# A change to a kernel

A Trainium2 kernel in raw Bass. Each change is traced through the code before it is run; then its result is given, and at the end why.

## The inputs

From the reference program:

~~~python
D_MODEL = 1024
BATCH = 1
SEQ = 512
DEPTH = 1
PLE_DIM = 256
A_HEADS = 8
A_HEAD_DIM = 64
A_WIDTH = A_HEADS * A_HEAD_DIM
DILATED_PATTERNS = ((128, 1), (512, 4), (2048, 16))
ATT_BLOCK = 128
B_HEADS = 4
B_HEAD_DIM = 128
B_WIDTH = B_HEADS * B_HEAD_DIM
CONV_WIDTH = 4
DELTA_CHUNK = 64
MIX_WIDTH = A_WIDTH + B_WIDTH
IN_SIZES = (A_WIDTH, A_WIDTH, A_WIDTH, B_WIDTH, B_WIDTH, B_WIDTH, B_WIDTH, B_HEADS, B_HEADS)
IN_COLS = sum(IN_SIZES)
N_EXPERTS = 32
TOP_K = 4
D_EXPERT = D_MODEL
SWIGLU_LIMIT = 7.0
SWIGLU_ALPHA = 1.702
MOE_BLOCK = 128
LN_EPS = 1e-5
RMS_EPS = 1e-6
L2_EPS = 1e-6
DEEPNORM_ALPHA = (2.0 * DEPTH) ** 0.25
DEEPNORM_BETA = (8.0 * DEPTH) ** -0.25
kernel_name = "hymba_dilated_deltanet_moe_deepnorm"
~~~

The reference program's inputs, by name, type and shape:

~~~text
x: float32 [1, 512, 1024]
p: float32 [1, 1, 512, 256]
w_in: float32 [1, 1024, 3592]
conv_w: float32 [1, 4, 1536]
a_log: float32 [1, 4]
dt_bias: float32 [1, 4]
gnorm_w: float32 [1, 128]
w_out: float32 [1, 1024, 1024]
ln1_g: float32 [1, 1024]
ln1_b: float32 [1, 1024]
w_router: float32 [1, 1024, 32]
b_router: float32 [1, 32]
w_gate_up: float32 [1, 32, 1024, 2048]
b_gate_up: float32 [1, 32, 2048]
w_down: float32 [1, 32, 1024, 1024]
b_down: float32 [1, 32, 1024]
w_ple_gate: float32 [1, 1024, 1024]
b_ple_gate: float32 [1, 1024]
w_ple_proj: float32 [1, 256, 1024]
ln2_g: float32 [1, 1024]
ln2_b: float32 [1, 1024]
~~~

## The kernel

This version passes the check below. Parts that the changes do not touch are left out, as marked.

~~~python
import math
from contextlib import ExitStack
import numpy as np
import concourse.bass as bass
from concourse import mybir
F32 = mybir.dt.float32
F32R = mybir.dt.float32r
BF16 = mybir.dt.bfloat16
I32 = mybir.dt.int32
U32 = mybir.dt.uint32
ALU = mybir.AluOpType
ACT = mybir.ActivationFunctionType
AX = mybir.AxisListType
P = 128
SEQ = 512
D = 1024
NT = SEQ // P
KD = D // P
# ... lines 19 to 21 left out
NE = 32
TOPK = 4
FE = 1024
KF = FE // P
TW = 2 * FE
BLOCK_TILES = KD + KF // 2
# ... lines 28 to 33 left out
BLK = KD * 512
# ... lines 35 to 63 left out
    return c
def table_rows():
    t = np.zeros((P, NE * CAP // P * 4), np.int32)
    t[:, 0::4] = SKIP
    t[:, 1::4] = SKIP
    return t
def payload():
    t = np.zeros((P, NT, TOPK, 4), np.int32)
    for tt in range(NT):
        tok = tt * P + np.arange(P)
        t[:, tt, :, 0] = tok[:, None]
        t[:, tt, :, 1] = tok[:, None] * TOPK + np.arange(TOPK)
    return t.reshape(P, NT * TOPK * 4)
def hybrid_layer(nc, x, xT, pT, w_in, conv_w, a_log, dt_bias, gnorm_w, w_out, ln1_g, ln1_b,
                 w_router, b_router, w_gate_up, b_gate_up, w_down, b_down,
                 w_ple_gate, b_ple_gate, w_ple_proj, ln2_g, ln2_b, consts, table0, pay0, out):
    ctx = ExitStack()
    with ctx:
        def sb(name, shape, dt=F32):
            return ctx.enter_context(nc.sbuf_tensor(name, shape, dt))
        def sem(name):
            return ctx.enter_context(nc.semaphore(name))
        x1_rows = nc.dram_tensor("x1_rows", (SEQ, D), F32, kind="Internal").ap()
        x1_cols = nc.dram_tensor("x1_cols", (P, KD, SEQ), F32, kind="Internal").ap()
        y_rows = nc.dram_tensor("y_rows", (SEQ * TOPK, D), F32, kind="Internal").ap()
        table = nc.dram_tensor("dispatch_table", (NE * CAP, 4), I32, kind="Internal").ap()
        bias_parts = nc.dram_tensor("bias_parts", (NE, 3, 2 * FE), BF16, kind="Internal").ap()
        with nc.sbuf_tensor("W", [P, 3 * FE * KD], F32) as W:
            pass
        WR = sb("WR", [P, 3 * FE * KD], F32R)
        def w_in_view(ring, s):
            return ring[:, s * BLK:(s + 1) * BLK].rearrange("p (k n) -> p k n", k=KD)
        w_in_raw = [w_in_view(W, s) for s in range(SLOTS)]
        w_in_lo = [w_in_view(WR, s) for s in range(SLOTS)]
        w_in_hi = [w_in_view(WR, SLOTS + s) for s in range(2)]
        XTH = w_in_view(WR, SLOTS + 2)
        gu_tile = [W[:, k * 2 * FE:(k + 1) * 2 * FE] for k in range(KD)]
        dn_tile = [W[:, (2 * KD + k) * FE:(2 * KD + k + 1) * FE] for k in range(KF)]
        LT = W[:, 0:2048].rearrange("p (h n) -> p h n", h=HB)
        KB = W[:, 2048:4096].rearrange("p (h n) -> p h n", h=HB)
        KDEC = W[:, 4096:6144].rearrange("p (h n) -> p h n", h=HB)
        VB = W[:, 6144:8192].rearrange("p (h n) -> p h n", h=HB)
        AT = W[:, 8192:10240].rearrange("p (h n) -> p h n", h=HB)
# ... lines 107 to 114 stand in the diff
        S2 = sb("S2", [P, 3, SEQ])
        with ExitStack() as front:
            def sf(name, shape):
                return front.enter_context(nc.sbuf_tensor(name, shape, F32))
            with nc.sbuf_tensor("XA", [P, KD, SEQ], F32) as XA:
                pass
            XTL = front.enter_context(nc.sbuf_tensor("XTL", [P, KD, SEQ], F32R))
            MXA = sf("MXA", [P, 4, SEQ])
            PT = sf("PT", [P, 4, SEQ])
            DT = sf("DT", [P, 12, SEQ])
            VT = sf("VT", [P, NT, SEQ])
        w_hi = sb("w_hi", [P, 2, TW], F32R)
        w_lo = sb("w_lo", [P, 2, TW], F32R)
        xh, xl, ah, al = (sb(n, [P, KD, P], F32R) for n in ("xh", "xl", "ah", "al"))
        ET = sb("ET", [P, 4, FE])
        g_t, u_t, s_t, y_t = (ET[:, j, :] for j in range(4))
        MXB = XA[:, 0:4, :]
        ST = [XA[:, 4, :], XA[:, 5, :]]
        VN = XA[:, 6, :]
        YT = XA[:, 7, :]
        X1T = DT[:, 4:12, :]
# ... lines 136 to 144 stand in the diff
        ones = C[:, C_ONES:C_ONES + P]
        upper = C[:, C_UPPER:C_UPPER + P]
        negm = C[:, C_NEGM:C_NEGM + P]
        strict = C[:, C_STRICT:C_STRICT + P]
        w_ba = sb("w_ba", [P, KD, 2 * HB])
        w_ba_hi, w_ba_lo = (sb(n, [P, KD, 2 * HB], F32R) for n in ("w_ba_hi", "w_ba_lo"))
        cw = sb("cw", [P, 12, 4])
        na = sb("na", [P, HB])
        dtb = sb("dtb", [P, HB])
        nw = sb("nw", [P, P])
        w_rt = sb("w_rt", [P, KD, NE])
        b_rt = sb("b_rt", [NE, 1])
        logitT = DT[0:NE, 1, :]
        b_dn = XA[0:NE, 6:8, :].rearrange("p a n -> p (a n)")
        b_pg = (VT[0:1, 2, :], S2[0:1, 2, :])
        small = sb("small", [P, 512])
        cols = [small[:, j * 16:(j + 1) * 16] for j in range(32)]
        BA = small[:, 0:32]
        BAT = S2[0:2 * HB, 2, :]
        BETA, GG, GC, GL, EGC, EGL, EKD, BKE, XX, E1, SP1 = cols[2:13]
        nmax, den, rden = (small[:, 208 + 32 * j:240 + 32 * j] for j in range(3))
        MS, RSD = cols[19], cols[20]
        stat = small[:, 336:336 + 12]
        mv = small[:, 348:350]
        std = small[:, 350:354]
        rstd = small[:, 354:358]
        shift_by = small[:, 358:362]
        junk = sb("junk", [P, P])
        eps_l2, eps_rms, eps_ln, one_c = (sb(n, [P, 1]) for n in ("eps_l2", "eps_rms", "eps_ln", "one_c"))
        s_ple = (XA[:, 4:6, :], ET[:, 1, :].rearrange("p (a n) -> p a n", a=2))
        logit = sb("logit", [P, NT, NE])
        topv = sb("topv", [P, NT, 8])
        topi = sb("topi", [P, NT, 8], U32)
        topf = sb("topf", [P, NT, TOPK])
        gate = sb("gate", [P, NT, TOPK])
        gsum = sb("gsum", [P, NT, 1])
        memb = sb("memb", [P, NT, NE])
        onehot = S2[:, 2, :].rearrange("p (n e) -> p n e", e=NE)
        work = DT[:, 1, :].rearrange("p (n e) -> p n e", e=NE)
        rowf = sb("rowf", [P, NT * TOPK])
        rowi = sb("rowi", [P, NT * TOPK], U32)
        gmat = sb("gmat", [P, NT, NE])
# ... lines 187 to 201 left out
        ld_x0 = [sem(f"ld_x0_{q}") for q in range(4)]
        ld_w = [sem(f"ld_w{j}") for j in range(SLOTS)]
        def w_in_loads(blk):
            return 16 * (blk // SLOTS + (1 if blk % SLOTS else 0))
        ld_wout, ld_x, ld_ln, ld_ple = (sem(n) for n in ("ld_wout", "ld_x", "ld_ln", "ld_ple"))
        PLE_LOADS = (16 * 4, 16 * 8)
        st_bias, st_table, st_x1, ld_slots = (sem(n) for n in ("st_bias", "st_table", "st_x1", "ld_slots"))
        ld_gu = [sem(f"ld_gu{k}") for k in range(KD)]
        ld_dn = [sem(f"ld_dn{q}") for q in range(KF // 2)]
        ld_bias, ld_xslot, st_out = (sem(n) for n in ("ld_bias", "ld_xslot", "st_out"))
        ld_y = [[sem(f"ld_y{t}_{pair}") for pair in range(2)] for t in range(NT)]
        (split_done, x_hi, x_lo, wi_hi, wi_lo, proj_done, evac_done, conv_done, ba_split, ba_mm, ba_rows, ba_done, silu_done,
         sc_mm, sc_read, sc_exp, sc_max, p_norm, tr_mm, tr_evac, o_mm, o_evac,
         sq_done, nrm_mm, nrm_ln, nrm_rs, nrm_done, gates_f, gc_mm, gsc_done,
         dp_bc, dp_arg, dp_kb, dp_e, dp_dec, dp_decs, dp_la, dp_lt, dp_tr, dp_kdec, dp_kbvb, dp_qdec,
         dt_ready, dt_mm, dd_ready, inv_a, inv_t1, inv_b, w_mm, w_evac,
         st_zero, scan_v, scan_vn, scan_s, scan_st, scan_o, sq_sum, rms_done, y_norm, y_gated, yt_mm, mix_ready,
         mix_mm, mix_read, ln_mv, ln_std, x1_ready, xt_mm, xt_evac,
         rt_t, rt_biased, rt_mm, rt_memb, pos_mm, route_exp, route_e, gm_ready, gT_mm, gT_evac, extra_ready,
         ple_gmm, ple_mm, ple_sig, ple_read, rows_ready, tab_done,
         dch, ach) = (sem(n) for n in (
            "split_done x_hi x_lo wi_hi wi_lo proj_done evac_done conv_done ba_split ba_mm ba_rows ba_done silu_done "
            "sc_mm sc_read sc_exp sc_max p_norm tr_mm tr_evac o_mm o_evac "
            "sq_done nrm_mm nrm_ln nrm_rs nrm_done gates_f gc_mm gsc_done "
            "dp_bc dp_arg dp_kb dp_e dp_dec dp_decs dp_la dp_lt dp_tr dp_kdec dp_kbvb dp_qdec "
            "dt_ready dt_mm dd_ready inv_a inv_t1 inv_b w_mm w_evac "
            "st_zero scan_v scan_vn scan_s scan_st scan_o sq_sum rms_done y_norm y_gated yt_mm mix_ready "
            "mix_mm mix_read ln_mv ln_std x1_ready xt_mm xt_evac "
            "rt_t rt_biased rt_mm rt_memb pos_mm route_exp route_e gm_ready gT_mm gT_evac extra_ready "
            "ple_gmm ple_mm ple_sig ple_read rows_ready tab_done dch ach").split())
        (xg_zero, gathered, xgt_mm, xh_ready, xl_ready, hi_ready, lo_ready, hi_used, w_used, h_read, g_ready, sig_ready, m_ready,
         act_ready, at_mm, ah_ready, al_ready, y_evac, y_sent, dg_ready, gi_ready,
         fin_pair, fin_rstd, fin_scaled, fin_times, fin_done, pool_steps) = (sem(n) for n in (
            "xg_zero gathered xgt_mm xh_ready xl_ready hi_ready lo_ready hi_used w_used h_read g_ready sig_ready m_ready "
            "act_ready at_mm ah_ready al_ready y_evac y_sent dg_ready gi_ready "
            "fin_pair fin_rstd fin_scaled fin_times fin_done pool_steps").split())
        block = ctx.enter_context(nc.Block())
        w_in_k = w_in[0].rearrange("(k p) n -> p k n", p=P)
        w_out_k = w_out[0].rearrange("(k p) n -> p k n", p=P)
        w_pg_k = w_ple_gate[0].rearrange("(k p) n -> p k n", p=P)
        w_pj_k = w_ple_proj[0].rearrange("(k p) n -> p k n", p=P)
        gu_d = w_gate_up[0].rearrange("e (k p) n -> e k p n", p=P)
# ... lines 244 to 249 stand in the diff
            return i * BLOCK_TILES + KD + BLOCK_TILES - KF // 2
        DN_LAST = NE * BLOCK_TILES - KF // 2
        def extra_at(j):
            return j * BLOCK_TILES + NE * BLOCK_TILES
        QUARTERS = [slice(q, q + KD // 4) for q in range(0, KD, KD // 4)]
        HALVES = [slice(q, q + KD // 2) for q in range(0, KD, KD // 2)]
        def split_steps(blk):
            return 2 * (blk + 1) if blk else 0
        def bank_free(eng, g):
            if g >= 2:
                f = g - 2
                if f < 12:
                    eng.wait_ge(evac_done, f + 1)
                elif f < 24:
                    eng.wait_ge(conv_done, f - 11)
                else:
                    eng.wait_ge(evac_done, f - 11)
        @block.sync
        def _(sp):
            for part, loaded in zip(QUARTERS, ld_x0):
                sp.dma_start(XA[:, part, :], xT[:, part, :]).then_inc(loaded, 16)
                sp.dma_start(w_in_raw[0][:, part, :], w_in_k[:, part, 0:512]).then_inc(loaded, 16)
            sp.dma_start(w_in_raw[1], w_in_k[:, :, 512:1024]).then_inc(ld_w[1], 16)
            sp.dma_start(C[:, :], consts).then_inc(ld_c, 16)
            sp.dma_start(DT[0:NE, 0:4, :].rearrange("p a n -> p (a n)"), b_gate_up[0]).then_inc(ld_bgu, 16)
            sp.dma_start(w_in_raw[2], w_in_k[:, :, 1024:1536]).then_inc(ld_w[2], 16)
            sp.dma_start(w_ba[:, :, :], w_in_k[:, :, 3584:3592]).then_inc(ld_small, 16)
            sp.dma_start(cw[:, :, :], conv_w).then_inc(ld_small, 16)
            sp.dma_start(na[:, :], a_log.partition_broadcast(P)).then_inc(ld_small, 16)
            sp.dma_start(dtb[:, :], dt_bias.partition_broadcast(P)).then_inc(ld_small, 16)
            sp.dma_start(nw[:, :], gnorm_w.partition_broadcast(P)).then_inc(ld_small, 16)
            sp.dma_start(w_rt[:, :, :], w_router[0].rearrange("(k p) n -> p k n", p=P)).then_inc(ld_small, 16)
            sp.dma_start(b_rt[:, :], b_router.rearrange("o n -> n o")).then_inc(ld_small, 16)
            sp.dma_start(pay[:, :, :].rearrange("p n w -> p (n w)"), pay0).then_inc(ld_small, 16)
            sp.dma_start(table.rearrange("(p r) w -> p (r w)", p=P), table0).then_inc(st_table, 16)
            sp.wait_ge(split_done, 3)
            parts = DT[0:NE, 8:12, :].rearrange("p a n -> p (a n)").bitcast(BF16)
            sp.dma_start(bias_parts[:, 0, :], parts[:, 0:2 * FE]).then_inc(st_bias, 16)
            sp.dma_start(bias_parts[:, 1, :], parts[:, 2 * FE:4 * FE]).then_inc(st_bias, 16)
            low = DT[0:NE, 4:6, :].rearrange("p a n -> p (a n)").bitcast(BF16)
            sp.dma_start(bias_parts[:, 2, :], low[:, 0:2 * FE]).then_inc(st_bias, 16)
            for j in range(SLOTS, NBLK):
# ... lines 292 to 295 left out
            sp.dma_start(W[:, 16384:24576].rearrange("p (k n) -> p k n", k=KD), w_out_k).then_inc(ld_wout, 16)
# ... lines 297 to 302 left out
            sp.dma_start(LN[:, 0, :], ln1_g.partition_broadcast(P)).then_inc(ld_ln, 16)
            sp.dma_start(LN[:, 1, :], ln1_b.partition_broadcast(P)).then_inc(ld_ln, 16)
            sp.dma_start(S2[:, 0:2, :], pT).then_inc(ld_ple, 16)
            sp.dma_start(b_pg[0], b_ple_gate[:, 0:512]).then_inc(ld_ple, 16)
            sp.wait_ge(scan_o, NT)
            sp.dma_start(PG[0], w_pg_k[:, :, 0:512]).then_inc(ld_ple, 16)
            for k in range(6):
                sp.dma_start(gu_tile[k], gu_d[0, k]).then_inc(ld_gu[k], 16)
            sp.wait_ge(st_bias, 48)
            sp.dma_start(bias_t, bias_parts[0]).then_inc(ld_bias, 16)
            sp.wait_ge(x1_ready, 1)
            sp.dma_start(x1_rows[0:P, :], X1[:, 0, :]).then_inc(st_x1, 16)
            sp.wait_ge(mix_mm, NT)
            for q in range(KF // 2):
                sp.dma_start(dn_pair[q], dn_d[0, q]).then_inc(ld_dn[q], 16)
            sp.wait_ge(scan_vn, NT)
            sp.wait_ge(yt_mm, NT)
            sp.dma_start(b_dn, b_down[0]).then_inc(ld_wout, 16)
            for t in range(1, NT):
                sp.wait_ge(x1_ready, t + 1)
                sp.dma_start(x1_rows[t * P:(t + 1) * P, :], X1[:, t, :]).then_inc(st_x1, 16)
            sp.wait_ge(xt_evac, 2 * NT)
            sp.dma_start(x1_cols, X1T).then_inc(st_x1, 16)
            sp.wait_ge(tab_done, 16 * NT * TOPK)
            sp.dma_start(slots[:, :, :], table.rearrange("(e c) w -> c e w", c=CAP)[0:P]).then_inc(ld_slots, 16)
            sp.wait_ge(ple_mm, NT)
            for k in (6, 7):
                sp.dma_start(gu_tile[k], gu_d[0, k]).then_inc(ld_gu[k], 16)
            sp.dma_start(PJ[1], w_pj_k[:, :, 512:1024]).then_inc(ld_ple, 16)
            sp.dma_start(b_pg[1], b_ple_gate[:, 512:1024]).then_inc(ld_ple, 16)
            def load_gate_up(e, before):
                for k in range(KD):
                    sp.wait_ge(lo_ready, before + k + 1)
                    sp.dma_start(gu_tile[k], gu_d[e, k]).then_inc(ld_gu[k], 16)
                    if k == 2:
                        sp.wait_ge(w_used, before + 1)
                        sp.dma_start(bias_t, bias_parts[e]).then_inc(ld_bias, 16)
            def load_down(e, before):
                for q in range(KF // 2):
                    sp.wait_ge(lo_ready, before + q + 1)
                    sp.dma_start(dn_pair[q], dn_d[e, q]).then_inc(ld_dn[q], 16)
            load_gate_up(1, 0)
            load_gate_up(2, gu_at(1))
            load_down(1, dn_at(0))
# ... lines 347 to 356 stand in the diff
                    sp.wait_ge(y_sent, (j + NE) * 16)
# ... lines 358 to 368 stand in the diff
                for k in range(TOPK):
# ... lines 370 to 375 stand in the diff
                else:
                    sp.wait_ge(x1_ready, NT + 1)
                sp.dma_start(out[t * P:(t + 1) * P, :], X1[:, t, :]).then_inc(st_out, 16)
            sp.wait_ge(st_out, 16 * NT)
        @block.tensor
        def _(pe):
            mm, tr = nc.tensor.matmul, nc.tensor.transpose
            def project(g):
                blk, j = divmod(g, 4)
                bank_free(pe, g)
                js = slice(j * P, (j + 1) * P)
                for n, ks in enumerate(QUARTERS if blk == 0 else HALVES):
                    if g == 0:
                        pe.wait_ge(x_lo, n + 1)
                    if j == 0:
                        pe.wait_ge(wi_lo, split_steps(blk) + n + 1)
                    for k in range(ks.start, ks.stop):
                        for x, w in ((XTH, w_in_hi[blk % 2]), (XTL, w_in_hi[blk % 2]), (XTH, w_in_lo[blk % SLOTS])):
                            ends = dict(start=(k == 0 and x is XTH and w is w_in_hi[blk % 2]),
                                        stop=(k == KD - 1 and w is w_in_lo[blk % SLOTS]))
                            if blk in (2, 6):
                                last = mm(bank[g % 2], x[:, k, js], w[:, k, :], **ends)
                            else:
                                last = mm(bank[g % 2], w[:, k, js], x[:, k, :], **ends)
                last.then_inc(proj_done, 1)
            def scores(n):
                h, i = divmod(n, NT)
                r0, c = (h % 2) * EA, h // 2
                if n >= 2:
                    pe.wait_ge(sc_read, n - 1)
                mm(bank[2 + n % 2][:, 0:(i + 1) * P], QK[r0:r0 + EA, c, i * P:(i + 1) * P],
                   QK[r0:r0 + EA, 4 + c, 0:(i + 1) * P], start=True, stop=True).then_inc(sc_mm, 1)
            def transpose_probs(n):
                i = n % NT
                pe.wait_ge(p_norm, n + 1)
                if n >= 2:
                    pe.wait_ge(tr_evac, n - 1)
                for kt in range(i + 1):
                    last = tr(bank[4 + n % 2][:, kt * P:(kt + 1) * P], S2[:, n % 3, kt * P:(kt + 1) * P], ident)
                last.then_inc(tr_mm, 1)
            def attend(h):
                r0 = (h % 2) * EA
                pe.wait_ge(tr_evac, NT * (h + 1))
# ... lines 419 to 608 left out
            def ple_gate(n):
                half, t = divmod(n, NT)
                if t == 0:
                    pe.wait_ge(ld_ple, PLE_LOADS[half])
                if n == 0:
                    pe.wait_ge(y_norm, NT)
                    pe.wait_ge(xt_evac, 2)
                if n >= 2:
                    pe.wait_ge(ple_sig, n - 1)
                for k in range(KD):
                    mm(bank[2 + n % 2], (X1T, X1C)[half][:, k, t * P:(t + 1) * P], PG[half][:, k, :],
                       start=(k == 0), stop=False)
                mm(bank[2 + n % 2], ones[0:1, :], b_pg[half], start=False, stop=True).then_inc(ple_gmm, 1)
# ... lines 622 to 636 left out
            ple_gate(0)
# ... lines 638 to 646 left out
            def ple_rest(n):
                half, t = divmod(n, NT)
                s = slice(t * P, (t + 1) * P)
                if n == 0:
                    pe.wait_ge(gT_evac, 1)
                    pe.wait_ge(ld_wout, 32)
                if half == 0:
                    if n:
                        pe.wait_ge(ple_read, n)
                    for q in range(2):
                        mm(bank[6 + q], gT[:, s], b_dn[:, q * 512:(q + 1) * 512], start=True, stop=True)
                elif n >= 2:
                    pe.wait_ge(ple_read, n - 1)
                b = bank[PROJ_BANK[half] + n % 2]
                mm(b, S2[:, 0, s], PJ[half][:, 0, :], start=True, stop=False)
                mm(b, S2[:, 1, s], PJ[half][:, 1, :], start=False, stop=True).then_inc(ple_mm, 1)
# ... lines 663 to 680 left out
            def gate_up(i, at):
# ... lines 682 to 687 left out
                for k in range(KD):
                    pe.wait_ge(hi_ready, at + k + 1)
# ... lines 690 to 694 left out
                    pe.wait_ge(lo_ready, at + k + 1)
# ... lines 696 to 699 left out
            def down(i, at):
                pe.wait_ge(al_ready, i + 1)
                pe.wait_ge(y_evac, i + 1)
                for q in range(KF // 2):
                    pe.wait_ge(hi_ready, at + q + 1)
# ... lines 705 to 712 left out
                    pe.wait_ge(lo_ready, at + q + 1)
                    for j in range(2):
                        k = 2 * q + j
                        for n in range(2):
                            last = mm(bank[4 + n], ah[:, k, :], w_lo[:, q % 2, j * FE + n * 512:j * FE + (n + 1) * 512],
                                      start=False, stop=(k == KF - 1))
                    last.then_inc(w_used, 1)
            def rows_in(i):
                pe.wait_ge(gathered, i * 16 + 16)
                if not isinstance(i, int) or i >= 2:
                    pe.wait_ge(al_ready, i - 1)
                transpose_rows(i, xg, xgt_mm)
            def acts(i, rows):
                pe.wait_ge(act_ready, i + 1)
                pe.wait_ge(xl_ready, rows)
                transpose_rows(i, g_t, at_mm)
            ple_gate(1)
            ple_rest(0)
            for t in range(2, NT):
                ple_gate(t)
                ple_rest(t - 1)
            pe.wait_ge(gathered, 16)
            pe.wait_ge(extra_ready, 1)
            transpose_rows(0, xg, xgt_mm, first_bank=0)
            ple_rest(NT - 1)
            pe.wait_ge(ple_sig, NT)
            gate_up(0, gu_at(0))
            pe.wait_ge(ple_read, NT)
            rows_in(1)
            gate_up(1, gu_at(1))
            acts(0, 2)
            rows_in(2)
            down(0, dn_at(0))
            acts(1, 3)
            with pe.Fori(2, NE - 1) as i:
                gate_up(i, gu_at(i))
                rows_in(i + 1)
                down(i - 1, dn_at(i - 1))
                acts(i, i + 2)
            gate_up(NE - 1, gu_at(NE - 1))
            down(NE - 2, dn_at(NE - 2))
            acts(NE - 1, NE)
            down(NE - 1, DN_LAST)
            pe.wait_ge(extra_ready, 1)
            n_extra = pe.value_load(extra_i[0:1, 32:33], min_val=0, max_val=15)
            with pe.If(n_extra > 0):
                with pe.Fori(0, n_extra) as j:
                    pe.wait_ge(al_ready, j + NE)
                    rows_in(j + NE)
# ... lines 762 to 772 stand in the diff
            chain = [0]
            def link(ins):
                chain[0] += 1
                ins.then_inc(ach, 1)
                act.wait_ge(ach, chain[0])
            def w_in_upper(blk):
                for n, ks in enumerate(QUARTERS if blk == 0 else HALVES):
                    if blk == 0:
                        act.wait_ge(ld_x0[n], 32)
                        A(XTH[:, ks, :], XA[:, ks, :], ACT.Copy).then_inc(x_hi, 1)
                    else:
                        act.wait_ge(ld_w[blk % SLOTS], w_in_loads(blk))
                    if blk >= 2:
                        act.wait_ge(proj_done, 4 * (blk - 1))
                    A(w_in_hi[blk % 2][:, ks, :], w_in_raw[blk % SLOTS][:, ks, :], ACT.Copy).then_inc(wi_hi, 1)
            w_in_upper(0)
            w_in_upper(1)
            act.wait_ge(ld_small, 128)
            act.wait_ge(dch, 1)
            A(w_ba_hi[:, :, :], w_ba[:, :, :], ACT.Copy).then_inc(ba_split, 1)
            link(A(na[:, :], na[:, :], ACT.Exp))
            link(nc.scalar.mul(na[:, :], na[:, :], -1.0))
            for g in range(12):
                if g in (4, 8):
                    w_in_upper(g // 4 + 1)
                act.wait_ge(proj_done, g + 1)
                blk, j = divmod(g, 4)
                dst = (QK[:, j, :], QK[:, 4 + j, :], VT[:, j, :])[blk]
                A(dst, bank[g % 2], ACT.Copy).then_inc(evac_done, 1)
            def exps(n):
                i = n % NT
                act.wait_ge(sc_max, n + 1)
                s = S2[:, n % 3, 0:(i + 1) * P]
                A(s, s, ACT.Exp, bias=nmax[:, n:n + 1], accum_out=den[:, n:n + 1]).then_inc(sc_exp, 1)
            def evac_probs(n):
                h, i = divmod(n, NT)
                act.wait_ge(tr_mm, n + 1)
                if h:
                    act.wait_ge(o_mm, h)
                A(PT[:, 0:i + 1, i * P:(i + 1) * P],
                  bank[4 + n % 2][:, 0:(i + 1) * P].rearrange("p (k n) -> p k n", n=P), ACT.Copy).then_inc(tr_evac, 1)
            def evac_out(h):
                r0 = (h % 2) * EA
# ... lines 816 to 936 left out
            x1_evac(2)
            deviation(3)
            x1_evac(3)
            act.wait_ge(route_e, 3)
            A(gate[:, :, :], gate[:, :, :], ACT.Exp).then_inc(route_exp, 1)
            act.wait_ge(gT_mm, 1)
            A(gT, bank[0][0:NE, :], ACT.Copy).then_inc(gT_evac, 1)
            def ple_sigmoid(n):
                act.wait_ge(ple_gmm, n + 1)
                if n >= 2:
                    act.wait_ge(ple_read, n - 1)
                A(s_ple[n // NT][:, n % 2, :], bank[2 + n % 2], ACT.Sigmoid).then_inc(ple_sig, 1)
            for t in range(NT):
                ple_sigmoid(t)
                if t == NT - 1:
                    act.wait_ge(xgt_mm, 1)
                    A(xh[:, :, :], PS[:, 0:2, :].rearrange("p b n -> p (b n)").rearrange("p (k n) -> p k n", k=KD),
                      ACT.Copy).then_inc(xh_ready, 1)
                if t == 1:
                    act.wait_ge(ld_gu[0], 16)
                    A(w_hi[:, 0, :], gu_tile[0], ACT.Copy).then_inc(hi_ready, 1)
            six_seven = PS[:, 6:8, :].rearrange("p b n -> p (b n)").rearrange("p (k n) -> p k n", k=KD)
            def rows_out(i):
                act.wait_ge(xgt_mm, i + 1)
                A(xh[:, :, :], six_seven, ACT.Copy).then_inc(xh_ready, 1)
            def sigmoid(i):
                act.wait_ge(g_ready, i + 1)
                A(s_t, g_t, ACT.Sigmoid, scale=1.702).then_inc(sig_ready, 1)
            def acts_out(i):
                act.wait_ge(at_mm, i + 1)
                A(ah[:, :, :], six_seven, ACT.Copy).then_inc(ah_ready, 1)
            def y_out(i, at):
                act.wait_ge(w_used, at + KF // 2)
                act.wait_ge(dg_ready, i + 1)
                A(y_t, PS[:, 4:6, :].rearrange("p b n -> p (b n)"), ACT.Copy,
                  scale=d_idx[:, 1:2].bitcast(F32)).then_inc(y_evac, 1)
            def hi_parts(i, raws, loads, at, first, last):
                for k in range(first, last):
                    act.wait_ge(loads[k], i * 16 + 16)
                    if not isinstance(at, int) or at + k >= 2:
                        act.wait_ge(hi_used, at + k - 1)
                        act.wait_ge(lo_ready, at + k - 1)
                    A(w_hi[:, k % 2, :], raws[k], ACT.Copy).then_inc(hi_ready, 1)
            def hi_gu(i, at, first, last):
# ... lines 981 to 986 stand in the diff
            hi_gu(0, gu_at(0), 1, KD)
            rows_out(1)
            sigmoid(0)
            def turn(i, rows=True, first=False):
                hi_gu(i, gu_at(i), 0, 2)
                if first:
                    hi_gu(i, gu_at(i), 2, KD)
                    acts_out(i - 1)
                else:
                    y_out(i - 2, dn_at(i - 2))
                    acts_out(i - 1)
                    hi_gu(i, gu_at(i), 2, KD)
                hi_dn(i - 1, dn_at(i - 1), 0, 2)
                if rows:
                    rows_out(i + 1)
                sigmoid(i)
                hi_dn(i - 1, dn_at(i - 1), 2, 4)
            turn(1, first=True)
# ... lines 1005 to 1014 stand in the diff
            with act.If(n_extra > 0):
                with act.Fori(0, n_extra) as j:
                    rows_out(j + NE)
# ... lines 1018 to 1024 stand in the diff
                deviation(t, norm=1)
                if t < NT - 1:
                    act.wait_ge(fin_rstd, t + 1)
                    A(X1[:, t, :], X1[:, t, :], ACT.Identity, scale=rstd[:, t:t + 1],
                      bias=shift_by[:, t:t + 1]).then_inc(fin_scaled, 1)
        @block.vector
        def _(dve):
            V = nc.vector
            chain = [0]
            def link(ins):
                chain[0] += 1
                ins.then_inc(dch, 1)
                dve.wait_ge(dch, chain[0])
            V.memset(eps_l2[:, :], L2_EPS)
            V.memset(eps_rms[:, :], RMS_EPS)
            V.memset(eps_ln[:, :], LN_EPS)
            V.memset(one_c[:, :], 1.0)
            link(V.memset(ones3[:, :], 1.0))
            def w_in_lower(blk):
                for n, ks in enumerate(QUARTERS if blk == 0 else HALVES):
                    if blk == 0:
                        dve.wait_ge(x_hi, n + 1)
                        V.tensor_tensor(XTL[:, ks, :], XA[:, ks, :], XTH[:, ks, :].bitcast(F32),
                                        ALU.subtract).then_inc(x_lo, 1)
                    dve.wait_ge(wi_hi, split_steps(blk) + n + 1)
                    V.tensor_tensor(w_in_lo[blk % SLOTS][:, ks, :], w_in_raw[blk % SLOTS][:, ks, :],
                                    w_in_hi[blk % 2][:, ks, :].bitcast(F32), ALU.subtract).then_inc(wi_lo, 1)
            w_in_lower(0)
            w_in_lower(1)
            dve.wait_ge(ba_split, 1)
            V.tensor_tensor(w_ba_lo[:, :, :], w_ba[:, :, :], w_ba_hi[:, :, :].bitcast(F32),
                            ALU.subtract).then_inc(ba_split, 1)
            dve.wait_ge(ld_bgu, 16)
            b32 = DT[0:NE, 0:4, :].rearrange("p a n -> p (a n)")
            rest = DT[0:NE, 4:8, :].rearrange("p a n -> p (a n)")
            parts = DT[0:NE, 8:12, :].rearrange("p a n -> p (a n)").bitcast(BF16)
            hi, mid = parts[:, 0:2 * FE], parts[:, 2 * FE:4 * FE]
            low = DT[0:NE, 4:6, :].rearrange("p a n -> p (a n)").bitcast(BF16)
            link(V.tensor_copy(hi, b32))
            link(V.tensor_tensor(rest, b32, hi, ALU.subtract))
            link(V.tensor_copy(mid, rest))
            link(V.tensor_tensor(b32, rest, mid, ALU.subtract))
            V.tensor_copy(low, b32).then_inc(split_done, 3)
# ... lines 1068 to 1240 left out
            def residual(c):
# ... lines 1242 to 1247 left out
                if c == 0:
                    dve.wait_ge(ld_ln, 32)
# ... lines 1250 to 1328 left out
            for t in range(NT):
# ... lines 1330 to 1339 left out
                if t == 1:
                    dve.wait_ge(hi_ready, 1)
                    V.tensor_tensor(w_lo[:, 0, :], gu_tile[0], w_hi[:, 0, :].bitcast(F32),
                                    ALU.subtract).then_inc(lo_ready, 1)
            six_seven = PS[:, 6:8, :].rearrange("p b n -> p (b n)").rearrange("p (k n) -> p k n", k=KD)
            def lo_parts(raws, at, first, last):
                for k in range(first, last):
                    dve.wait_ge(hi_ready, at + k + 1)
                    if not isinstance(at, int) or at + k >= 2:
                        dve.wait_ge(w_used, at + k - 1)
                    V.tensor_tensor(w_lo[:, k % 2, :], raws[k], w_hi[:, k % 2, :].bitcast(F32),
                                    ALU.subtract).then_inc(lo_ready, 1)
            def clamp(i, at):
                dve.wait_ge(w_used, at + KD)
                if not isinstance(i, int) or i:
                    dve.wait_ge(at_mm, i)
                V.tensor_scalar(g_t, PS[:, 0:2, :].rearrange("p b n -> p (b n)"), 7.0, None,
                                ALU.min).then_inc(g_ready, 1)
                V.tensor_scalar(u_t, PS[:, 2:4, :].rearrange("p b n -> p (b n)"), 7.0, -7.0,
                                ALU.min, ALU.max).then_inc(h_read, 1)
                dve.wait_ge(sig_ready, i + 1)
                V.tensor_tensor(s_t, g_t, s_t, ALU.mult).then_inc(m_ready, 1)
            def swiglu(i):
                dve.wait_ge(h_read, i + 1)
                dve.wait_ge(m_ready, i + 1)
                V.scalar_tensor_tensor(g_t, u_t, 1.0, s_t, ALU.add, ALU.mult).then_inc(act_ready, 1)
            def rows_rest(i):
                dve.wait_ge(xh_ready, i + 1)
                V.tensor_tensor(xl[:, :, :], six_seven, xh[:, :, :].bitcast(F32), ALU.subtract).then_inc(xl_ready, 1)
            def acts_rest(i):
                dve.wait_ge(ah_ready, i + 1)
                V.tensor_tensor(al[:, :, :], six_seven, ah[:, :, :].bitcast(F32), ALU.subtract).then_inc(al_ready, 1)
            dve.wait_ge(ple_read, NT)
            lo_parts(gu_tile, gu_at(0), 1, KD)
            rows_rest(1)
            clamp(0, gu_at(0))
            swiglu(0)
            def turn(i, rows=True, first=False):
                lo_parts(gu_tile, gu_at(i), 0, 2)
                if first:
                    lo_parts(gu_tile, gu_at(i), 2, KD)
                    acts_rest(i - 1)
                else:
                    acts_rest(i - 1)
                    lo_parts(gu_tile, gu_at(i), 2, KD)
                lo_parts(dn_raw, dn_at(i - 1), 0, 2)
                clamp(i, gu_at(i))
                lo_parts(dn_raw, dn_at(i - 1), 2, 3)
                swiglu(i)
                if rows:
                    rows_rest(i + 1)
                lo_parts(dn_raw, dn_at(i - 1), 3, 4)
            turn(1, first=True)
# ... lines 1393 to 1401 stand in the diff
                with dve.Fori(0, n_extra) as j:
                    rows_rest(j + NE)
                    lo_parts(gu_tile, extra_at(j), 0, KD)
                    clamp(j + NE, extra_at(j))
                    swiglu(j + NE)
                    acts_rest(j + NE)
                    lo_parts(dn_raw, extra_at(j) + KD, 0, 4)
            def add_ple(t):
                ple_product(NT + t)
                half = X1[:, t, 512:1024]
                V.tensor_tensor(half, half, s_ple[1][:, t % 2, :], ALU.add).then_inc(ple_read, 1)
                dve.wait_ge(ple_read, NT + t + 1)
            add_ple(0)
            for t in range(NT):
                row = X1[:, t, :]
                dve.wait_ge(ld_y[t][1], 32)
                for k in (2, 3):
                    link(V.tensor_tensor(row, row, y_in(t, k), ALU.add))
                dve.wait_ge(fin_pair, t + 1)
                link(V.tensor_tensor(row, row, y_in(t, 0), ALU.add))
                if t:
                    add_ple(t)
                if t < NT - 1:
                    moments(t, norm=1)
                    dve.wait_ge(ln_std, NT + t + 1)
                    link(V.reciprocal(rstd[:, t:t + 1], std[:, t:t + 1]))
                    V.scalar_tensor_tensor(shift_by[:, t:t + 1], mv[:, 0:1], -1.0, rstd[:, t:t + 1], ALU.mult,
                                           ALU.mult).then_inc(fin_rstd, 1)
                else:
                    dve.wait_ge(ld_ln, 64)
                    centre(t, LN2[:, 0, :], norm=1)
                    divide_shift(t, LN2[:, 1, :], x1_ready, norm=1)
        @block.gpsimd
        def _(pool):
            G = nc.gpsimd
            pool.wait_ge(proj_done, 24)
            pool.wait_ge(silu_done, 2)
            for n in range(8):
                G.tensor_tensor(SQ[:, n, :], DT[:, n, :], DT[:, n, :], ALU.mult).then_inc(sq_done, 1)
            pool.wait_ge(proj_done, 28)
            G.memset(ST[0], 0.0).then_inc(st_zero, 1)
            pool.wait_ge(ld_c, 16)
# ... lines 1444 to 1511 left out
            n_extra = pool.value_load(extra_i[0:1, 32:33], min_val=0, max_val=15)
            with pool.If(n_extra > 0):
                with pool.Fori(0, n_extra) as j:
# ... lines 1515 to 1524 left out
            def shift(t):
                pool.wait_ge(fin_scaled, t + 1)
                G.tensor_tensor(X1[:, t, :], X1[:, t, :], LN2[:, 0, :], ALU.mult).then_inc(fin_times, 1)
                pool.wait_ge(fin_times, t + 1)
                G.tensor_tensor(X1[:, t, :], X1[:, t, :], LN2[:, 1, :], ALU.add).then_inc(fin_done, 1)
            pool.wait_ge(ld_ln, 64)
# ... lines 1531 to 1537 left out
def kernel(**inputs):
# ... lines 1539 to 1543 left out
    arrays = {
# ... lines 1545 to 1554 left out
        "ln2_g": a["ln2_g"].reshape(D), "ln2_b": a["ln2_b"].reshape(D),
# ... lines 1556 to 1565 left out
~~~

## The check

Each version is built for the chip and then run in the instruction-level simulator with its race detector on. The run must end, and the outputs must be finite and agree with the reference within bounds. A version can fail by a data race, a semaphore race, a deadlock, NaN or inf, wrong values, a read of memory that it has not written, or a refusal by the build. The simulator fills memory that was never written with NaN and refuses most reads of bytes that still belong to an earlier tile. The race detector takes semaphore waits and drains, with what follows from them, as order. Queue order serves between TensorE's matmuls and transposes, except in the row-tile case below; on another engine it does not order a compute instruction's write after an earlier compute instruction's read, whatever the distance. It also counts as data races, when nothing orders them, two engines on one PSUM bank and 32-partition quadrant, reads included; two matmuls from different row tiles of one tiling mode into one bank and quadrant; and two Pool instructions in which different Q7 cores both read or both write the same 16 partitions, the cores being counted from each operand's start partition. A wait on an engine's compute instruction covers its earlier compute instructions. Most reads of SBUF or PSUM bytes last written under another tensor's name are refused, padding included.

## Change 1, to the kernel above

~~~diff
--- before.py
+++ after.py
@@ -107,8 +107,8 @@
         T1 = W[:, 10240:12288].rearrange("p (h n) -> p h n", h=HB)
         SQ = W[:, (SLOTS + 1) * BLK:(SLOTS + 2) * BLK].rearrange("p (n c) -> p n c", n=8)
         DD = W[:, 12288:16384].rearrange("p (h c s n) -> p h c s n", h=HB, c=NT, s=2)
-        PG = [W[:, o:o + BLK].rearrange("p (k n) -> p k n", k=KD) for o in (6 * TW, 2 * TW)]
-        X1C = W[:, 0:BLK].rearrange("p (k n) -> p k n", k=KD)
+        PG = [W[:, o:o + BLK].rearrange("p (k n) -> p k n", k=KD) for o in (6 * TW, 6 * TW)]
+        X1C = W[:, 4 * TW:6 * TW].rearrange("p (k n) -> p k n", k=KD)
         QK = sb("QK", [P, KD, SEQ])
         X1 = QK[:, :, :].rearrange("p k n -> p (k n)").rearrange("p (t n) -> p t n", t=NT)
         ZT = sb("ZT", [P, NT, SEQ])
@@ -136,9 +136,9 @@
         xg = ZT[:, 0:2, :].rearrange("p a n -> p (a n)")
         PJ = (VT[:, 0:2, :], ZT[:, 2:4, :])
         LN = PT[:, :, :].rearrange("p a n -> p (a n)").rearrange("p (k n) -> p k n", k=2)
-        LN2 = W[:, 4 * TW:5 * TW].rearrange("p (k n) -> p k n", k=2)
+        LN2 = W[:, 8 * TW:9 * TW].rearrange("p (k n) -> p k n", k=2)
         def y_in(t, k):
-            tile = ((6, 7), (9, 10), (5, 8), (11, 6))[t][k // 2]
+            tile = ((0, 1), (2, 3), (9, 10), (11, 0))[t][k // 2]
             return W[:, tile * TW + (k % 2) * D:tile * TW + (k % 2 + 1) * D]
         C = sb("C", [P, C_TOTAL])
         ident = C[:, C_IDENT:C_IDENT + P]
@@ -244,6 +244,7 @@
         dn_d = w_down[0].rearrange("e (q j p) n -> e q p j n", p=P, j=2)
         dn_raw = [W[:, (KD + q) * TW:(KD + q + 1) * TW] for q in range(KF // 2)]
         dn_pair = [t.rearrange("p (j n) -> p j n", j=2) for t in dn_raw]
+        dn_last = gu_tile[0:KF // 2]
         def gu_at(i):
             return 0 if isinstance(i, int) and i == 0 else i * BLOCK_TILES - KF // 2
         def dn_at(i):
@@ -347,10 +348,13 @@
             with sp.Fori(2, NE - 1) as i:
                 load_gate_up(i + 1, gu_at(i))
                 load_down(i, dn_at(i - 1))
-            load_down(NE - 1, dn_at(NE - 2))
+            for q in range(KF // 2):
+                sp.wait_ge(lo_ready, gu_at(NE - 1) + q + 1)
+                sp.dma_start(dn_last[q].rearrange("p (j n) -> p j n", j=2), dn_d[NE - 1, q]).then_inc(ld_x0[q], 16)
             sp.wait_ge(extra_ready, 1)
             n_extra = sp.value_load(extra_i[0:1, 32:33], min_val=0, max_val=15)
             with sp.If(n_extra > 0):
+                sp.wait_ge(lo_ready, NE * BLOCK_TILES)
                 with sp.Fori(0, n_extra) as j:
                     e = sp.value_load(extra_i[0:1, bass.ds(j, 1)], min_val=0, max_val=NE - 1)
                     row = sp.value_load(extra_i[0:1, bass.ds(j + 16, 1)], min_val=0, max_val=NE * CAP - P)
@@ -358,11 +362,9 @@
                     sp.dma_start(xslot[:, :], table[bass.ds(row, P), :]).then_inc(ld_xslot, 16)
                     load_gate_up(e, extra_at(j - 1))
                     load_down(e, extra_at(j - 1) + KD)
-            sp.wait_ge(lo_ready, extra_at(n_extra - 1) + 5)
+            sp.wait_ge(lo_ready, extra_at(n_extra - 1) + KD)
             sp.dma_start(X1C, x1_cols).then_inc(ld_ple, 16)
             sp.dma_start(PG[1], w_pg_k[:, :, 512:1024]).then_inc(ld_ple, 16)
-            sp.dma_start(LN2[:, 0, :], ln2_g.partition_broadcast(P)).then_inc(ld_ln, 16)
-            sp.dma_start(LN2[:, 1, :], ln2_b.partition_broadcast(P)).then_inc(ld_ln, 16)
             sp.wait_ge(y_sent, (n_extra + NE) * 16)
             for t in range(NT):
                 rows = y_rows[t * P * TOPK:(t + 1) * P * TOPK, :].rearrange("(p k) n -> p k n", k=TOPK)
@@ -370,6 +372,9 @@
                     if (t, k) == (3, 2):
                         sp.wait_ge(ln_mv, NT + 1)
                     sp.dma_start(y_in(t, k), rows[:, k, :]).then_inc(ld_y[t][k // 2], 16)
+                if t == 0:
+                    sp.dma_start(LN2[:, 0, :], ln2_g.partition_broadcast(P)).then_inc(ld_ln, 16)
+                    sp.dma_start(LN2[:, 1, :], ln2_b.partition_broadcast(P)).then_inc(ld_ln, 16)
             for t in range(NT):
                 if t < NT - 1:
                     sp.wait_ge(fin_done, t + 1)
@@ -762,11 +767,9 @@
                     gate_up(j + NE, extra_at(j))
                     acts(j + NE, j + NE + 1)
                     down(j + NE, extra_at(j) + KD)
-            ple_gate(NT)
-            for t in range(1, NT):
+            for t in range(NT):
                 ple_gate(NT + t)
-                ple_rest(NT + t - 1)
-            ple_rest(2 * NT - 1)
+                ple_rest(NT + t)
         @block.scalar
         def _(act):
             A = nc.scalar.activation
@@ -981,6 +984,8 @@
                 hi_parts(i, gu_tile, ld_gu, at, first, last)
             def hi_dn(i, at, first, last):
                 hi_parts(i, dn_raw, ld_dn, at, first, last)
+            def hi_dn_last(first, last):
+                hi_parts(2, dn_last, ld_x0, DN_LAST, first, last)
             act.wait_ge(ple_read, NT)
             act.wait_ge(st_x1, 16 * (NT + 1))
             A(junk[:, 0:1], one_c[:, :], ACT.Copy).then_inc(y_evac, 1)
@@ -1005,10 +1010,10 @@
             with act.Fori(2, NE - 1) as i:
                 turn(i)
             turn(NE - 1, rows=False)
-            hi_dn(NE - 1, DN_LAST, 0, 2)
+            hi_dn_last(0, 2)
             y_out(NE - 2, dn_at(NE - 2))
             acts_out(NE - 1)
-            hi_dn(NE - 1, DN_LAST, 2, 4)
+            hi_dn_last(2, 4)
             y_out(NE - 1, DN_LAST)
             act.wait_ge(extra_ready, 1)
             n_extra = act.value_load(extra_i[0:1, 32:33], min_val=0, max_val=15)
@@ -1018,7 +1023,7 @@
                     hi_gu(j + NE, extra_at(j), 0, KD)
                     sigmoid(j + NE)
                     acts_out(j + NE)
-                    hi_dn(j + NE, extra_at(j) + KD, 0, 4)
+                    hi_dn(j + NE - 1, extra_at(j) + KD, 0, 4)
                     y_out(j + NE, extra_at(j) + KD)
             for t in range(NT):
                 ple_sigmoid(NT + t)
@@ -1393,9 +1398,9 @@
             with dve.Fori(2, NE - 1) as i:
                 turn(i)
             turn(NE - 1, rows=False)
-            lo_parts(dn_raw, DN_LAST, 0, 2)
+            lo_parts(dn_last, DN_LAST, 0, 2)
             acts_rest(NE - 1)
-            lo_parts(dn_raw, DN_LAST, 2, 4)
+            lo_parts(dn_last, DN_LAST, 2, 4)
             dve.wait_ge(extra_ready, 1)
             n_extra = dve.value_load(extra_i[0:1, 32:33], min_val=0, max_val=15)
             with dve.If(n_extra > 0):
~~~

### Trace

1. Hunks in order.
- Views: `PG[1]` moves to float offset 6*TW and `X1C` to 4*TW:6*TW, both in `W`.
- `LN2` moves to 8*TW:9*TW, and the `y_in` tile map changes.
- `dn_last = gu_tile[0:KF // 2]` is a new alias.
- SP: the last expert's down weights go to `dn_last` and count on `ld_x0[q]`. A `lo_ready` wait of NE*BLOCK_TILES is added inside the `If`. The wait before `X1C` becomes `+ KD` instead of `+ 5`. The `LN2` loads move behind the y loads of t=0.
- PE: the tail becomes gate, rest, gate, rest.
- ACT: `hi_dn_last` is added, and the extra loop uses `hi_dn(j + NE - 1, ...)`.
- DVE: `lo_parts(dn_last, DN_LAST, ...)`.

2. Geometry. `W` has 3*1024*8 = 24576 floats per partition and TW = 2048, so there are 12 tiles, 0 to 11. `gu_tile` is tiles 0-7 and `dn_raw` is 8-11. BLK = 4096 is two tiles. After the change `X1C` = 4,5; `PG[0]` = `PG[1]` = 6,7; `LN2` = 8; y pairs: t0 = 0,1, t1 = 2,3, t2 = 9,10, t3 = 11,0. Of the tail's data only tile 0 is used twice. Nothing grows and every slice ends at or before 24576.

3. Position counts. gu0 is 0-7 and gu_at(1)=8. dn_at(0)=0+8+8=16 and gu_at(2)=20. At the end gu_at(31)=368 (368-375), dn_at(30)=376 (376-379), DN_LAST=384-4=380 (380-383), extra_at(0)=384. The order is gapless.

4. Can the `dn_last` load overwrite a gate-up tile still being read? SP waits `lo_ready` >= 368+q+1. For q=0 that is 369, reached after DVE's subtract of tile 0 for expert 31. For q=3 it is 372, after tile 3. ACT reads the same raw tile earlier, and DVE passed `dve.wait_ge(hi_ready, at + k + 1)` before the subtract, so both readers are finished. The previous SP writes to tiles 0-3, `load_gate_up(31, gu_at(30))`, were consumed by those readers after their `ld_gu` waits. The overwrite is ordered.

5. Does the `ld_x0` count fit? QUARTERS is range(0,8,2), four entries, so `ld_x0` has four semaphores, matching KF//2 = 4. Each receives two increments of 16 in the prologue, giving 32, and the new load makes 48. `hi_parts(2, dn_last, ld_x0, ...)` waits 2*16+16 = 48. The earlier `act.wait_ge(ld_x0[n], 32)` is met long before SP sees `lo_ready` 369, since that follows ACT's own later work. No other increment can satisfy either wait.

6. `ld_dn` now misses one round. Experts 0 to 30 give 31*16 = 496. Turn 31 runs `hi_dn(30, ...)`, waiting 30*16+16 = 496. Extra j=0 loads to 512, and `hi_dn(31)` waits 31*16+16 = 512; j=1 gives 528 on both sides. `ld_gu` has 32 rounds before the extras and `hi_gu(j + NE)` waits (j+33)*16, unchanged and matching.

7. Is the data path the same for expert 31? The DMA uses `dn_last[q].rearrange("p (j n) -> p j n", j=2)` with `dn_d[NE - 1, q]`, the shape of `dn_pair`. ACT and DVE both read `dn_last[k]`, k 0 to 3, at positions 380-383. PE reads only `w_hi`/`w_lo`. All writes and reads use the name `W`, so no foreign-name read appears.

8. Is this a race? The added `sp.wait_ge(lo_ready, NE * BLOCK_TILES)` demands 384, all of dn31 consumed, ahead of the Fori. For j=1, before = 384, and tile k waits 385+k, the extra's own read. `load_down` for j=0 waits 381..384, beyond dn30's 376-379 in tiles 8-11. The hazard is closed for every trip.

9. Can that 384 wait hang? The 384th `lo_ready` needs ACT's high parts, the `dn_last` DMAs already issued, and PE's `w_used` progress on expert 31. None waits on anything SP issues after the wait. No cycle.

10. `X1C` and `PG[1]`: with n_extra=0 SP waits 372+8 = 380. gu31 ended at 376, so tiles 4-7 are free, while dn31 may still sit in tiles 0-3, which these two loads do not touch. With n_extra=1 the wait is 384+8 = 392: the extra's eight gate-up tiles are consumed; its down tiles are 8-11. With two it is 404, by the same reasoning. Old `+ 5` would not cover tiles 5-7, and the changed constant does. `x1_cols` is in DRAM already, since ACT waited `st_x1` 16*(NT+1) before its later high parts and that chain reaches `lo_ready`.

11. Y loads into tiles 0-3 and 9-11 and `LN2` into 8 follow `sp.wait_ge(y_sent, (n_extra + NE) * 16)`. The count is a total, so every y store finished. Pool's store lines are left out; the value stored is `y_t`, and ACT produces it after `w_used` reaches at+4 (384 for expert 31). PE raised that after `lo_ready` 384. All raw tiles, `dn_last` included, have been read.

12. Reuse of tile 0: loads (3,2) and (3,3) follow `sp.wait_ge(ln_mv, NT + 1)`. That increment comes from the final moments of t=0, behind DVE's linked add of `y_in(0, 0)`, which itself follows `fin_pair` 1. Tile 1 (y_in(0,2), y_in(0,3)) is not reused. `y_in(0, 1)`'s reader on Pool stands in omitted lines, but `fin_pair` is what joins that pair. The role matches old tile 6 exactly.

13. Could the moved `LN2` loads deadlock? Pool has `pool.wait_ge(ld_ln, 64)`; if its pair sums come after it, `ln_mv` 5 would depend on these loads. They are issued after t=0's four loads and before the `(3, 2)` wait, with no SP wait between. DVE's `ld_ln` 64 wait is at t=3. No hang.

14. PE tail. `ple_gate(4)` waits `ld_ple` 128: four early loads plus PJ[1], b_pg[1], X1C, PG[1] make eight. So `ple_rest(4)` right behind it finds PJ[1] landed. Values: gate4 `ple_sig` 3, rest4 `ple_read` 3; gate5 4, rest5 4; gate6 5, rest6 5; gate7 6, rest7 6.
- `ple_sig` 5 comes from ACT's first sigmoid, after `ple_gmm` 5.
- `ple_read` 5 is `add_ple(0)`, needing only gate4 and rest4.
- ACT's sigmoid 5 follows `fin_rstd` 1, which DVE gives after t=0 without needing n=5.
- `ple_read` 6 needs sigmoid 5 and rest5, both issued before gate7.

The chain advances.

15. Does rest4 lose bank protection by standing ahead of gate5? gate5 only added `ple_sig` 4, already waited for before `gate_up(0)`. rest6 formerly had `ple_sig` 6 ahead of it. Its bank was last read by the product of n=4, covered by its own `ple_read` 5. PROJ_BANK is in omitted lines, but no ordering against y evacuation is lost. gate and rest accumulation groups each start and stop whole, so their interleaving breaks no bank's written bits.

16. Weighing: no fault is found in the printed lines. The riskiest new access is the extra pass's first gate-up load over tiles 0-3 still holding expert 31's down weights, closed by `sp.wait_ge(lo_ready, NE * BLOCK_TILES)`. Next is the `X1C`/`PG[1]` load, closed by `+ KD`. The remaining risk lies in omitted Pool and product lines. The forecast is a pass.

Verdict before the run: it passes the check (chance of passing: 88 in 100).

### Result

The version passed the check.

## Why change 1 passed

A near version failed with a semaphore race:

~~~text
SemaphoreRace: Activation (I-3994) waits for semaphore $126 ld_dn0 >= 496, which can be met by SP (I-265) (incremented it to 496) and also by SP (I-293) (incremented it to 512): on hardware the wait may pass after either.
~~~

From that version to this one:

~~~diff
--- before.py
+++ after.py
@@ -351,5 +351,5 @@
             for q in range(KF // 2):
                 sp.wait_ge(lo_ready, gu_at(NE - 1) + q + 1)
-                sp.dma_start(dn_last[q].rearrange("p (j n) -> p j n", j=2), dn_d[NE - 1, q]).then_inc(ld_dn[q], 16)
+                sp.dma_start(dn_last[q].rearrange("p (j n) -> p j n", j=2), dn_d[NE - 1, q]).then_inc(ld_x0[q], 16)
             sp.wait_ge(extra_ready, 1)
             n_extra = sp.value_load(extra_i[0:1, 32:33], min_val=0, max_val=15)
@@ -983,6 +983,8 @@
             def hi_gu(i, at, first, last):
                 hi_parts(i, gu_tile, ld_gu, at, first, last)
-            def hi_dn(i, at, first, last, raws=dn_raw):
-                hi_parts(i, raws, ld_dn, at, first, last)
+            def hi_dn(i, at, first, last):
+                hi_parts(i, dn_raw, ld_dn, at, first, last)
+            def hi_dn_last(first, last):
+                hi_parts(2, dn_last, ld_x0, DN_LAST, first, last)
             act.wait_ge(ple_read, NT)
             act.wait_ge(st_x1, 16 * (NT + 1))
@@ -1009,8 +1011,8 @@
                 turn(i)
             turn(NE - 1, rows=False)
-            hi_dn(NE - 1, DN_LAST, 0, 2, dn_last)
+            hi_dn_last(0, 2)
             y_out(NE - 2, dn_at(NE - 2))
             acts_out(NE - 1)
-            hi_dn(NE - 1, DN_LAST, 2, 4, dn_last)
+            hi_dn_last(2, 4)
             y_out(NE - 1, DN_LAST)
             act.wait_ge(extra_ready, 1)
@@ -1022,5 +1024,5 @@
                     sigmoid(j + NE)
                     acts_out(j + NE)
-                    hi_dn(j + NE, extra_at(j) + KD, 0, 4)
+                    hi_dn(j + NE - 1, extra_at(j) + KD, 0, 4)
                     y_out(j + NE, extra_at(j) + KD)
             for t in range(NT):
~~~

The easiest break was the early load of expert 31's down weights. It is issued at `lo_ready` >= 369 to 372, when DVE has split gate-up tiles 0 to 3 of that expert. At that moment ACT need not yet have passed `hi_dn(i - 1, ...)` of turn 31, which waits for `ld_dn` at 30*16+16 = 496.

The near version counted this load on `ld_dn[q]`. Nothing ordered its increment to 512 behind ACT's wait or behind the increment to 496, which is what the message reports: 496 "can be met" by I-265 and by I-293. The DMA page of the Trainium skill gives the same rule. Two DMAs in flight on one semaphore can fill each other's count, so a wait may pass before the earlier data has landed.

In the kernel before the change, `load_down(NE - 1, dn_at(NE - 2))` waited for `lo_ready` 377 to 380. Those counts come after the split of expert 30's down tiles, hence after the 496 waits.

Here `.then_inc(ld_x0[q], 16)` uses semaphores whose earlier waits, for 32, lie in ACT's prologue. The new wait is 2*16+16 = 48. `ld_dn` stays at 496 until the extra pass, whose load to 512 follows `sp.wait_ge(lo_ready, NE * BLOCK_TILES)` and is matched by `hi_dn(j + NE - 1, ...)`.

On a chip. No chip run of this version is shown, and a pass in the simulator leaves that open.

The trace in hindsight. The forecast was right. Step 5 decided it: 32 plus 16 makes 48, and the old `ld_x0` waits are over before `lo_ready` 369. Step 6 has the matching 496 and 512, but does not say that an early load on `ld_dn` would race.

Step 10 is false as worded: "Old `+ 5` would not cover tiles 5-7". With `n_extra` = 0 it waits for 372+5 = 377, past the 376 that ends expert 31's gate-up tiles. With one extra pass it waits for 389, and only with an extra pass are tiles 5 to 7 uncovered.

Steps 11, 12 and 15 lean on left-out Pool lines or `PROJ_BANK`. The pass settles these doubts for the checked run only. Whether that run took the extra pass is not shown.

To carry over. When a DMA is issued earlier than before, check for every wait for a lower count on its semaphore that the wait, or else the increments which that wait counts, are ordered before the DMA's increment. If neither holds for some wait, order the DMA behind that wait or behind those increments, or give the loads separate semaphores and recompute each later count on both.
